# A change to a kernel

A Trainium2 kernel in raw Bass. Each change is traced through the code before it is run; then its result is given, and at the end why.

## The inputs

From the reference program:

~~~python
D_MODEL = 1024
BATCH = 1
SEQ = 512
DEPTH = 2
CTX_LEN = 256
GRID_W = 64
HEAD_DIM = 64
D_MIX = D_MODEL
GROUP_W = D_MIX // 4
Q_BLOCK = 128
ROPE_THETA = 10000.0
NORM_EPS = 1e-6
D_FF = 2816
MLA_HEADS = 4
MLA_Q_RANK = 256
MLA_KV_RANK = 128
MLA_NOPE = 64
MLA_ROPE = 32
MLA_V = 64
RWKV_HEADS = 4
RWKV_N = 64
RWKV_W_LORA = 32
RWKV_A_LORA = 32
RWKV_G_LORA = 64
RWKV_LNX_EPS = 64e-5
NA_HEADS = 4
NA_WIN_R = 8
NA_WIN_C = 16
GQA_Q_HEADS = 4
GQA_KV_HEADS = 2
MLA_COLS = MLA_Q_RANK + MLA_KV_RANK + MLA_ROPE
RWKV_COLS = 3 * GROUP_W + 2 * RWKV_W_LORA + 2 * RWKV_A_LORA + RWKV_G_LORA
NA_COLS = 3 * GROUP_W
GQA_COLS = (GQA_Q_HEADS + 2 * GQA_KV_HEADS) * HEAD_DIM
N_IN_COLS = MLA_COLS + RWKV_COLS + NA_COLS + GQA_COLS
MIX_SPLITS = [MLA_COLS, MLA_COLS + RWKV_COLS, MLA_COLS + RWKV_COLS + NA_COLS]
kernel_name = 'hybrid_parallel_group_diffusion_trunk'
~~~

The reference program's inputs, by name, type and shape:

~~~text
x: float32 [1, 512, 1024]
c: float32 [1, 1024]
ctx: float32 [1, 256, 1024]
c_ctx: float32 [1024]
w_mod: float32 [2, 1024, 9216]
b_mod: float32 [2, 9216]
norm_ffn1: float32 [2, 1024]
ffn1_w_gu: float32 [2, 1024, 5632]
ffn1_w_down: float32 [2, 2816, 1024]
norm_mix: float32 [2, 1024]
w_in: float32 [2, 1024, 2656]
w_out: float32 [2, 1024, 1024]
mla_q_norm: float32 [2, 256]
mla_kv_norm: float32 [2, 128]
mla_w_uq: float32 [2, 256, 384]
mla_w_ukv: float32 [2, 128, 512]
mla_qn: float32 [2, 96]
mla_kn: float32 [2, 96]
rwkv_shift: float32 [2, 2, 960]
rwkv_w0: float32 [2, 2, 256]
rwkv_w2: float32 [2, 2, 32, 256]
rwkv_a0: float32 [2, 2, 256]
rwkv_a2: float32 [2, 2, 32, 256]
rwkv_g2: float32 [2, 64, 256]
rwkv_k_k: float32 [2, 256]
rwkv_k_a: float32 [2, 256]
rwkv_r_k: float32 [2, 4, 64]
rwkv_lnx_g: float32 [2, 256]
rwkv_lnx_b: float32 [2, 256]
na_qn: float32 [2, 64]
na_kn: float32 [2, 64]
na_rpb: float32 [2, 4, 15, 31]
gqa_qn: float32 [2, 64]
gqa_kn: float32 [2, 64]
norm_ffn2: float32 [2, 1024]
ffn2_w_gu: float32 [2, 1024, 5632]
ffn2_w_down: float32 [2, 2816, 1024]
~~~

## The kernel

This version passes the check below. Parts that the changes do not touch are left out, as marked.

~~~python
from contextlib import ExitStack
import numpy as np
import concourse.bass as bass
from concourse import mybir
F32 = mybir.dt.float32
F32R = mybir.dt.float32r
ACT = mybir.ActivationFunctionType
ALU = mybir.AluOpType
AXX = mybir.AxisListType.X
P = 128
D_MODEL, SEQ, CTX, DEPTH, D_FF = 1024, 512, 256, 2, 2816
GRID_W, GRID_R, HEAD = 64, 8, 64
# ... lines 13 to 24 left out
CH = 64
NCH = NT // CH
G_DECAY = float(np.exp(-0.5))
MASKED = -1e30
U_QC, U_KV, U_KR, U_RW, U_WA, U_GD, U_NQ, U_NK, U_GQ, U_GK = 0, 2, 3, 4, 10, 11, 12, 14, 18, 20
# ... lines 30 to 40 left out
CONSTS = ["ident", "ones", "ones64", "center64", "rot_g", "rot_m", "ident2", "sel_sums", "spread_a", "spread_b", "spread_c"]
class Signal:
    def __init__(self, sem, first=0):
        self.sem, self.base = sem, first
    def at(self, n):
        return self.base + n
    def phase_end(self, n):
        self.base += n
def build_trunk(nc, A):
    with ExitStack() as ctx:
        start = (nc.sbuf_base + 63) // 64 * 64
        R_H = start
        R_N = R_H + KD * NT * 4
        R_G = R_N + 2 * KD * NTP * 4
# ... lines 55 to 59 left out
        def at(name, shape, off, dt=F32):
            return nc.alloc_sbuf_tensor_at(name, shape, dt, offset=off)
# ... lines 62 to 67 left out
        TOK = NT * 4
# ... lines 69 to 85 left out
        K_ = {n: const[:, i, :] for i, n in enumerate(CONSTS)}
        cols_all = tmp("cols", [P, DEPTH, NCOL])
        mod_all = tmp("mod", [P, DEPTH, 2, N_MOD])
        cols, mod = [cols_all[:, i, :] for i in range(DEPTH)], [mod_all[:, i, :, :] for i in range(DEPTH)]
        moda = tmp("moda", [P, 2, KD])
        small = tmp("small", [P, 16])
# ... lines 92 to 119 left out
        def sem(name, first=0):
            return Signal(ctx.enter_context(nc.semaphore(name)), first)
# ... lines 122 to 147 left out
        EPS, LN_Q64, LN_Q96, EPS_KK, EPS_LNX, FOLD, LN_HALF, HALF_COL, HEAD_INV, HEAD_EPS, HEAD_LNC = 0, 1, 2, 3, 4, 5, 7, 8, 9, 10, 11
# ... lines 149 to 247 left out
        def setup():
            n_setup = [0]
            with nc.Block() as block:
# ... lines 251 to 253 left out
                    sp.dma_start(cols_all[:, :, :], A["cols"]).then_inc(setup_loaded.sem, 16)
# ... lines 255 to 261 left out
                def _(pool):
# ... lines 263 to 266 left out
                    for k in range(1, KD - 1):
# ... lines 268 to 270 left out
                        pool.tensor_tensor(sum_sq[:, 0:NT], sum_sq[:, 0:NT], h_sq[:, :], ALU.add).then_inc(sq_summed.sem, 1)
# ... lines 272 to 274 left out
                def _(act):
                    act.dma_start(h[:, :, :], A["xT"]).then_inc(setup_loaded.sem, 16)
                    act.dma_start(const[:, :, :], A["consts"]).then_inc(setup_loaded.sem, 16)
                    act.dma_start(small[:, :], A["small"]).then_inc(setup_loaded.sem, 16)
                    act.wait_ge(setup_loaded.sem, 80)
                    act.activation(cond[:, 0, :], c_raw[:, :], ACT.Tanh, scale=0.5).then_inc(cond_step.sem, 1)
                    copy_cond(act, (6, 6))
                @block.vector
                def _(dve):
                    dve.memset(ps[:, 0:MOD_FIRST // FIRST_GROUP, :], 0.0).then_inc(mod_zeroed.sem, 1)
                    dve.wait_ge(cond_step.sem, 1)
                    dve.scalar_tensor_tensor(out=cond[:, 1, :], in0=cond[:, 0, :], scalar=1.0, in1=c_raw[:, :],
                                             op0=ALU.add, op1=ALU.mult).then_inc(cond_ready.sem, 1)
# ... lines 288 to 335 left out
        def shifts_lo(dve, l, part, nt, o=0):
# ... lines 337 to 340 left out
            dve.tensor_tensor(hn_lo[:, :, nt:nt + 2], shifts_of(l, part), hn_hi[:, :, nt:nt + 2].bitcast(F32),
                              ALU.subtract).then_inc(hn_lo_ready.sem, 1)
        def gained_hi(act, tile, nt):
            for span, w in tokens_of(nt):
                mm = act.activation(hn_hi[:, bass.ds(tile, 1), span].rearrange("p a t -> p (a t)"),
                                    h[:, bass.ds(tile, 1), span].rearrange("p a t -> p (a t)"), ACT.Identity,
                                    scale=moda[:, w, bass.ds(tile, 1)])
# ... lines 348 to 357 left out
        def rstd_act(act, nt, half):
            act.wait_ge(ms_ready.sem, ms_ready.at(1))
            act.activation(lnv[:, 0:nt].rearrange("p (a t) -> p a t", a=2), sum_view(nt), ACT.Ln,
                           bias=small[:, EPS:EPS + 1], scale=1.0 / D_MODEL).then_inc(ln_done.sem, 1)
            act.wait_ge(ln_done.sem, ln_done.at(1))
            act.activation(rstd[:, 0:nt], lnv[:, 0:nt], ACT.Exp, scale=-0.5,
                           bias=small[:, LN_HALF:LN_HALF + 1] if half else 0.0).then_inc(rstd_ready.sem, 1)
# ... lines 365 to 370 left out
        def sums_dve(dve, nt, half):
# ... lines 372 to 374 left out
            dve.tensor_tensor(sum_sq[:, 0:nt], sum_sq[:, 0:nt], h_sq[:, 0:nt], ALU.add).then_inc(sum_ready.sem, 1)
# ... lines 376 to 378 left out
        def square_residual(pool, s, tile, n, summed, first=False):
# ... lines 380 to 387 left out
            pool.tensor_tensor(sum_sq[:, 0:NT], sum_sq[:, 0:NT], h_sq[:, :], ALU.add).then_inc(sq_summed.sem, 1)
# ... lines 389 to 412 left out
        def ffn(l, which, nt, following, mod_plan=None, more=True, fresh=False, nxt=None):
# ... lines 414 to 419 left out
            with nc.Block() as block:
# ... lines 421 to 449 left out
                def _(act):
# ... lines 451 to 459 left out
                    def gate_up(i, half, last):
# ... lines 461 to 466 left out
                        for span, w in tokens_of(nt):
                            mm = act.activation(gate[:, span], gate[:, span], ACT.Identity,
                                                bias=gate[:, nt + w:nt + w + 1])
# ... lines 470 to 494 left out
                def _(dve):
# ... lines 496 to 505 left out
                    def gate_up(i, half, last):
# ... lines 507 to 513 left out
                        dve.scalar_tensor_tensor(out=tanh_g[:, 0:nt], in0=tanh_g[:, 0:nt], scalar=1.0, in1=gate[:, 0:nt],
                                                 op0=ALU.add, op1=ALU.mult).then_inc(silu_ready.sem, 1)
# ... lines 516 to 529 left out
                        dve.tensor_tensor(g_lo[:, bass.ds(i, 1), 0:nt].rearrange("p a t -> p (a t)"), glu[:, 0:nt],
                                          g_hi[:, bass.ds(i, 1), 0:nt].rearrange("p a t -> p (a t)").bitcast(F32),
                                          ALU.subtract).then_inc(g_lo_ready.sem, 1)
# ... lines 533 to 602 left out
        def in_proj(l, mj0):
# ... lines 604 to 607 left out
            with nc.Block() as block:
# ... lines 609 to 656 left out
                def _(dve):
# ... lines 658 to 661 left out
                    def scale(i, s):
# ... lines 663 to 703 left out
        def out_proj(l, nt, following, nxt, spread):
            pairs = KD // 2
            COND_BANKS = (4, 6)
            with nc.Block() as block:
# ... lines 708 to 734 left out
                def _(dve):
                    split_lo(dve, 0, KD, 0)
                    for k in range(KD):
                        dve.wait_ge(mix_hi_ready.sem, mix_hi_ready.at(k + 1))
                        dve.tensor_tensor(g_lo[:, k, 0:nt], mix[:, k, 0:nt], g_hi[:, k, 0:nt].bitcast(F32),
                                          ALU.subtract).then_inc(mix_lo_ready.sem, 1)
# ... lines 741 to 777 left out
        bias = tmp("bias", [P, 4, 3, 256])
# ... lines 779 to 812 left out
        def qkv(l):
# ... lines 814 to 816 left out
            slots = [psf[:, 1024 * i:1024 * i + NT] for i in range(3)]
# ... lines 818 to 837 left out
            def rope_input(eng, x):
                if x == "qr":
                    eng.wait_ge(*freed(U_QR))
                else:
                    eng.wait_ge(rope_gained.sem, rope_gained.at(1 + GAINED.index(x)))
# ... lines 843 to 849 left out
            with nc.Block() as block:
                @block.sync
                def _(sp):
                    sp.dma_start(rope[:, :, :], A["rope"]).then_inc(mix_loaded.sem, 16)
                    sp.dma_start(bias[:, :, :, :], A["bias"][l]).then_inc(mix_loaded.sem, 16)
# ... lines 855 to 857 left out
                def _(act):
                    def square(x, t):
# ... lines 860 to 862 left out
                        act.activation(hsq[b % N_HSQ][:, :], t, ACT.Square).then_inc(hsq_ready.sem, 1)
# ... lines 864 to 876 left out
                    def rstds(rows, last, n):
                        act.wait_ge(hsq_summed.sem, sums_until(last))
                        act.activation(head_ln[rows, :], sq_sums[rows, :], ACT.Ln, bias=small[rows, HEAD_EPS:HEAD_EPS + 1],
                                       scale=small[rows, HEAD_INV:HEAD_INV + 1]).then_inc(head_ln_done.sem, 1)
                        act.wait_ge(head_ln_done.sem, head_ln_done.at(n))
                        act.activation(rstd_rows[rows, :], head_ln[rows, :], ACT.Exp, scale=-0.5,
                                       bias=small[rows, HEAD_LNC:HEAD_LNC + 1]).then_inc(head_rstd_ready.sem, 1)
# ... lines 884 to 891 left out
                    act.activation(head_ln[:, :], slots[U_KV_SUM % 3], ACT.Ln, bias=small[:, EPS:EPS + 1],
                                   scale=1.0 / P).then_inc(slot_freed[U_KV_SUM % 3].sem, 1)
                    act.wait_ge(*freed(U_KV_SUM))
                    act.activation(kv_rstd[:, :], head_ln[:, :], ACT.Exp, scale=-0.5).then_inc(head_rstd_ready.sem, 1)
# ... lines 896 to 899 left out
                    act.activation(q_rope[:, :], slots[U_QR % 3], ACT.Copy, scale=col("mqr")).then_inc(slot_freed[U_QR % 3].sem, 1)
# ... lines 901 to 1037 left out
                def _(dve):
# ... lines 1039 to 1050 left out
                    def add_rotated(x, tile):
                        dve.tensor_tensor(tile[:, LAT], rot_c[:, rope_at[x] % 2, :], rot_s[:, :], ALU.add).then_inc(roped.sem, 1)
# ... lines 1053 to 1060 left out
                    def values_out(use, n, t0):
                        dve.wait_ge(proj_ready.sem, proj_ready.at(n))
                        dve.tensor_copy(v_mla[:, t0:t0 + 3, :].rearrange("p a b -> p (a b)"),
                                        slots[use % 3]).then_inc(slot_freed[use % 3].sem, 1)
# ... lines 1065 to 1103 left out
                    dve.tensor_copy(head_rstd[:, :, :].rearrange("p t c -> p (t c)"),
                                    slots[U_STATS % 3][:, 0:NTT * N_STAT]).then_inc(slot_freed[U_STATS % 3].sem, 1)
# ... lines 1106 to 1128 left out
        def attention(l, nt):
# ... lines 1130 to 1176 left out
            with nc.Block() as block:
# ... lines 1178 to 1232 left out
                def _(act):
                    def exps(n, i):
# ... lines 1235 to 1237 left out
                        if scaled_by_act(n):
                            act.activation(stats[:, b:b + 1], stats[:, 12 + b:13 + b], ACT.Copy,
                                           scale=head_rstd[:, qt, stat:stat + 1]).then_inc(max_scaled.sem, 1)
# ... lines 1241 to 1245 left out
                        act.activation(probs[:, b, 0:nk], ps_s(n, i), ACT.Exp, bias=stats[:, b:b + 1],
                                       scale=head_rstd[:, qt, stat:stat + 1],
# ... lines 1248 to 1295 left out
                def _(dve):
                    a, b = COLS["mu0"]
                    a1, b1 = COLS["mu1"]
                    dve.tensor_tensor(keep[:, :], cols[l][:, a:b], cols[l][:, a1:b1], ALU.add).then_inc(keep_ready.sem, 1)
                    dve.wait_ge(keep_ready.sem, keep_ready.at(1))
                    dve.tensor_scalar(keep[:, :], keep[:, :], -1.0, 1.0, ALU.mult, ALU.add).then_inc(keep_ready.sem, 1)
                    def largest(n, i):
# ... lines 1303 to 1305 left out
                        if has_bias(n):
                            near = ps_s(n, i)[:, 0:256]
                            dve.scalar_tensor_tensor(out=near, in0=bias[:, 2 * hp + i, (0, 1, 1, 2)[qt], :],
                                                     scalar=head_rms[:, qt, 2 * hp + i:2 * hp + i + 1], in1=near,
                                                     op0=ALU.mult, op1=ALU.add).then_inc(biased.sem, 1)
# ... lines 1311 to 1368 left out
        kk_n = tmp("kk_n", [P, 2, NT])
# ... lines 1370 to 1373 left out
        half_bias = tmp("half_bias", [P, 8])
        half_ka, ka_mid = tmp("half_ka", [P, 2]), tmp("ka_mid", [P, 2])
# ... lines 1376 to 1378 left out
        ar = at("ar", [P, 3, NT], R_G + 12 * TOK)
        bk = at("bk", [P, 2, NT], R_G + 15 * TOK)
        bk_end = at("bk_end", [P, 2, NT], R_G + 17 * TOK)
# ... lines 1382 to 1385 left out
        trans = at("trans", [P, NCH, CH], R_G + 2 * TOK)
        s_add = at("s_add", [P, NCH, CH], R_G + 3 * TOK)
        sc = at("sc", [P, UNITS, 4, CH], R_W)
        lx = at("lx", [P, UNITS, CH], R_W + 8 * TOK)
# ... lines 1390 to 1393 left out
        y_sum = [at(f"y_sum{i}", [P, NT], R_N + (2 + i) * TOK) for i in range(2)]
        kd_sum = [at(f"kd_sum{i}", [P, NT], R_N + (KD + 2 + i) * TOK) for i in range(2)]
        p_step = sem("pool_step")
        v_step = sem("vector_step")
        a_step = sem("scalar_step")
        tanh_done, kk_raw = sem("tanh_done"), sem("kk_raw")
        sums_ready, rsq_ready = sem("head_sums_ready"), sem("head_rsqrt_ready")
# ... lines 1401 to 1407 stand in the diff
        mv_ready, mv_copied, w_ready, w_copied = sem("mv_ready"), sem("mv_copied"), sem("w_ready"), sem("w_copied")
        chunk_ready, reff_ready, yloc_copied, trans_ready, sadd_copied = (
            sem("chunk_products"), sem("r_eff_ready"), sem("y_loc_copied"), sem("trans_ready"), sem("s_add_copied"))
        state_ready, state_mm, y_ready, round_done = (sem("state_ready"), sem("state_product"), sem("y_ready"),
                                                      sem("round_done"))
        fin_ps, fin_v, fin_a = sem("final_products"), sem("final_vector"), sem("final_scalar")
        def rwkv(l, nt, following):
            ROUNDS = [(hp, d) for hp in range(2) for d in range(2)]
            SEGS = (LAT, CTXT)
            K_OF, R_OF, V_OF = U_RW + 2, U_RW, U_RW + 4
            slots = [psf[:, i * 1024:i * 1024 + NT] for i in range(4)]
            GROUPS, LEVELS = 3, 6
            UG = UNITS // GROUPS
            CTX_CH = list(range(SEQ // CH, NCH))
            LAT_CH = list(range(SEQ // CH))
            ORDER = [CTX_CH + LAT_CH, CTX_CH[::-1] + LAT_CH[::-1]]
            hr = lambda j: slice(64 * j, 64 * j + 64)
            by_chunk = lambda bank: ps[:, bank:bank + 2, 0:NTT * CH].rearrange("p b (t c) -> p t b c", c=CH)
            chunked = lambda x: x.rearrange("p (t b c) -> p t b c", b=2, c=CH)
            spans = ((0, 512), (512, NT))
            def sum_decays(dve, r):
                dve.wait_ge(gate_parts.sem, gate_parts.at(3 * r + 1))
                if r >= 1:
# ... lines 1431 to 1449 stand in the diff
                if d == 0:
                    link(eng.tensor_copy(kd_sum[hp][:, :], f[1][:, :]))
                else:
                    link(eng.tensor_tensor(kd_sum[hp][:, :], kd_sum[hp][:, :], f[1][:, :], ALU.add))
                eng.wait_ge(exps_out.sem, exps_out.at(5 * r + 1))
                eng.tensor_tensor(ar[:, 0, :], ar[:, 0, :], kk_n[:, hp, :], ALU.mult)
                eng.wait_ge(exps_out.sem, exps_out.at(5 * r + 2))
                eng.tensor_tensor(rho, rho, u[:, R_OF + hp, :], ALU.mult)
                eng.wait_ge(exps_out.sem, exps_out.at(5 * r + 3))
                link(eng.tensor_tensor(bk[:, 1, :], bk[:, 0, :], f[1][:, :], ALU.mult))
                eng.tensor_tensor(bk[:, 0, :], bk[:, 0, :], f[2][:, :], ALU.mult).then_inc(features.sem, 1)
# ... lines 1461 to 1466 stand in the diff
                @block.sync
                def _(sp):
                    sp.dma_start(lora[:, :], A["lora"][l]).then_inc(lora_loaded.sem, 16)
# ... lines 1470 to 1474 left out
                def _(act):
                    own = [0]
                    def link(ins):
# ... lines 1478 to 1484 stand in the diff
                        act.activation(a_mv[:, :, 64:128], slots[2].rearrange("p (a b) -> p a b", b=64),
                                       ACT.Copy).then_inc(mv_copied.sem, 1)
                    def gate_tanhs(r):
                        hp, d = ROUNDS[r]
                        for i in range(2):
                            act.wait_ge(lora_ready.sem, lora_ready.at(2 * r + i + 1))
# ... lines 1491 to 1496 stand in the diff
                        act.wait_ge(gate_tanh.sem, gate_tanh.at(2 * r + 2))
                        act.wait_ge(gate_parts.sem, gate_parts.at(3 * r + 1))
                        act.activation(f[0][:, :], f[1][:, :], ACT.Identity, scale=0.5, bias=half).then_inc(gate_parts.sem, 1)
# ... lines 1500 to 1505 stand in the diff
                        if r >= 1:
                            act.wait_ge(nat_turned.sem, nat_turned.at(4 * r))
# ... lines 1508 to 1516 stand in the diff
                    def copy_natural(r):
                        for i in range(4):
                            act.wait_ge(nat_turned.sem, nat_turned.at(4 * r + i + 1))
                            src = slots[2 + i % 2]
                            if i == 1:
                                dst = a_mv[:, :, 0:64]
                                src = src.rearrange("p (a b) -> p a b", b=64)
# ... lines 1524 to 1539 stand in the diff
                        if r + 1 < len(ROUNDS):
                            gate_tanhs(r + 1)
                        copy_mv(r)
                        if r + 1 < len(ROUNDS):
                            decays(r + 1)
                        for g in range(GROUPS):
                            gs = slice(g * UG, (g + 1) * UG)
                            act.wait_ge(w_ready.sem, w_ready.at(GROUPS * r + g + 1))
                            act.activation(neg_w[:, gs, :], ps[:, 2 + g, :].rearrange("p (a b) -> p a b", b=P),
                                           ACT.Copy, scale=-1.0).then_inc(w_copied.sem, 1)
# ... lines 1550 to 1554 left out
                        for i in range(NCH - 1):
                            act.wait_ge(state_mm.sem, state_mm.at(r * (NCH - 1) + i + 1))
                            act.activation(state[:, (i + 1) % 2, :], ps[:, 2 + i % 2, 0:CH], ACT.Copy).then_inc(state_ready.sem, 1)
# ... lines 1558 to 1560 left out
                    for hp in range(2):
                        act.wait_ge(fin_ps.sem, fin_ps.at(3 + hp))
                        act.activation(f[2 + hp][:, :], slots[1 - hp], ACT.Square).then_inc(fin_a.sem, 1)
                    for hp in range(2):
                        act.wait_ge(fin_ps.sem, fin_ps.at(5 + 2 * hp))
                        link(act.activation(f[2 + hp][:, :], slots[1 - hp], ACT.Ln, bias=small[:, EPS_LNX:EPS_LNX + 1],
                                            scale=1.0 / HEAD))
                        act.activation(f[2 + hp][:, :], f[2 + hp][:, :], ACT.Exp, scale=-0.5).then_inc(fin_a.sem, 1)
                @block.tensor
                def _(pe):
                    def low_rank(r):
                        hp, d = ROUNDS[r]
                        for i in range(2):
# ... lines 1574 to 1577 left out
                            mm.then_inc(lora_ready.sem, 1)
                    def turns(r):
                        hp = ROUNDS[r][0]
                        for i in range(4):
# ... lines 1582 to 1585 left out
                            if i == 2:
                                pe.wait_ge(features_end.sem, features_end.at(r + 1))
                            src = (u[:, V_OF + hp, :], ar[:, 0, :], bk_end[:, 0, :], bk_end[:, 1, :])[i]
                            for tt in range(NTT):
                                t = slice(tt * P, (tt + 1) * P)
                                mm = pe.transpose(slots[2 + i % 2][:, t], src[:, t], K_["ident"])
                            mm.then_inc(nat_turned.sem, 1)
                    def score_tile(r, tt):
                        if tt == 0:
                            pe.wait_ge(features.sem, features.at(r + 1))
# ... lines 1596 to 1599 left out
                            pe.wait_ge(wkv_masked.sem, wkv_masked.at(r * NTT + tt - 1))
                        for i in range(2):
                            for j, b in ((0, 0), (1, 1), (0, 1), (1, 0)):
                                c = slice(tt * P + b * CH, tt * P + (b + 1) * CH)
# ... lines 1604 to 1617 stand in the diff
                    for r, (hp, d) in enumerate(ROUNDS):
                        pe.wait_ge(wkv_masked.sem, wkv_masked.at((r + 1) * NTT))
                        pe.wait_ge(nat_copied.sem, nat_copied.at(4 * r + 4))
                        X0, M0, S0 = r * GROUPS * LEVELS, r * GROUPS * (LEVELS - 1), r * GROUPS * (LEVELS - 1)
                        for li in range(LEVELS):
                            for g in range(GROUPS):
# ... lines 1624 to 1631 left out
                                for i in range(UG):
                                    n = g * UG + i
                                    for b in range(2):
                                        mm = pe.matmul(ps[hr(b), 6 + q % 2, i * CH:(i + 1) * CH], sc[hr(b), n, 0, :],
                                                       K_["ident"][hr(b), hr(b)] if li == 0 else x_inv[hr(b), n, :],
# ... lines 1637 to 1649 left out
                            if li == 1:
                                if r + 1 < len(ROUNDS):
                                    pe.wait_ge(gate_tanh.sem, gate_tanh.at(2 * (r + 1) + 2))
# ... lines 1653 to 1705 left out
                        for i, c in enumerate(ORDER[d]):
                            pe.wait_ge(state_ready.sem, state_ready.at(r * NCH + i + 1))
                            if i < NCH - 1:
                                for j in range(2):
                                    mm = pe.matmul(ps[hr(j), 2 + i % 2, 0:CH], trans[hr(j), c, :], state[hr(j), i % 2, :],
# ... lines 1711 to 1715 left out
                            for j in range(2):
                                mm = pe.matmul(slots[0][hr(j), c * CH:(c + 1) * CH], state[hr(j), i % 2, :],
                                               r_eff[hr(j), c * CH:(c + 1) * CH], start=True, stop=True)
                            if i == NCH - 1:
                                mm.then_inc(y_ready.sem, 1)
                            if i + 1 < NCH - 1:
# ... lines 1722 to 1724 left out
                        if r + 1 < len(ROUNDS):
                            turns(r + 1)
                    def wide(out, w, x):
                        for a, e in spans:
# ... lines 1729 to 1734 stand in the diff
                    wide(slots[1], K_["center64"], y_sum[0])
                    pe.wait_ge(round_done.sem, round_done.at(4))
                    wide(slots[0], K_["center64"], y_sum[1])
                    for hp in range(2):
                        pe.wait_ge(fin_a.sem, fin_a.at(hp + 1))
                        pe.wait_ge(fin_v.sem, fin_v.at(5 + hp))
                        wide(slots[1 - hp], K_["ones64"], f[2 + hp])
                        pe.wait_ge(fin_v.sem, fin_v.at(3 + hp))
                        wide(slots[2 + hp], lora[0:64, 256 + hp * P:256 + (hp + 1) * P], u[0:64, U_GD, :])
                @block.vector
                def _(dve):
                    own = [0]
                    def link(ins):
                        own[0] += 1
# ... lines 1749 to 1772 stand in the diff
                        for tt in range(NTT):
                            bank = score_bank(tt)
                            dve.wait_ge(wkv_scores.sem, wkv_scores.at(r * NTT + tt + 1))
                            dve.tensor_tensor(sc[:, 2 * tt:2 * tt + 2, :, :].rearrange("p n a b -> p n (a b)"),
                                              ps[:, bank:bank + 2, 0:4 * CH],
                                              masks[:, d:d + 1, 0:4, :].rearrange("p o a b -> p o (a b)").broadcast_to(
                                                  [P, 2, 4 * CH]), ALU.mult).then_inc(wkv_masked.sem, 1)
                    mask_scores(0)
                    for r, (hp, d) in enumerate(ROUNDS):
                        dve.wait_ge(wkv_masked.sem, wkv_masked.at((r + 1) * NTT))
                        M0, S0 = r * GROUPS * (LEVELS - 1), r * GROUPS * (LEVELS - 1)
                        eye = K_["ident2"][:, 0:CH].rearrange("p (a b) -> p a b", a=1).broadcast_to([P, UG, CH])
                        def mask(i):
                            return masks[:, d, i:i + 1, :].broadcast_to([P, UG, CH])
                        for g in range(GROUPS):
# ... lines 1788 to 1790 left out
                            link(dve.tensor_tensor(x_inv[:, gs, :], ps[:, 6 + g % 2, 0:UG * CH].rearrange("p (a b) -> p a b", b=CH),
                                                   mask(4), ALU.mult))
                            dve.tensor_tensor(xt_inv[:, gs, :], xt_inv[:, gs, :], eye, ALU.add)
                            dve.tensor_tensor(x_inv[:, gs, :], x_inv[:, gs, :], eye, ALU.add).then_inc(x_ready.sem, 1)
                        for li in range(1, LEVELS):
# ... lines 1796 to 1803 left out
                            for g in range(GROUPS):
# ... lines 1805 to 1810 left out
                                dve.tensor_tensor(xt_inv[:, gs, :], xt_inv[:, gs, :],
                                                  ps[:, 3 + g, 0:UG * CH].rearrange("p (a b) -> p a b", b=CH),
                                                  ALU.subtract).then_inc(x_ready.sem, 1)
                        dve.memset(state[:, 0, :], 0.0).then_inc(state_ready.sem, 1)
                        if r == len(ROUNDS) - 1:
                            dve.wait_ge(exps_out.sem, exps_out.at(5 * r + 5))
                            dve.wait_ge(features.sem, features.at(r + 1))
                            for k in range(2):
                                dve.scalar_tensor_tensor(out=f[4 + k][:, :], in0=u[:, R_OF + k, :], scalar=col("rk", k),
                                                         in1=kd_sum[k][:, :], op0=ALU.mult, op1=ALU.mult).then_inc(fin_v.sem, 1)
# ... lines 1821 to 1823 left out
                        dve.wait_ge(exps_out.sem, exps_out.at(5 * r + 5))
                        link(dve.tensor_tensor(trans[:, :, :], i2, cd, ALU.mult))
                        dve.wait_ge(chunk_ready.sem, chunk_ready.at(2 * r + 1))
                        dve.tensor_tensor(trans[:, :, :].rearrange("p (t b) c -> p t b c", b=2), by_chunk(2),
                                          trans[:, :, :].rearrange("p (t b) c -> p t b c", b=2),
                                          ALU.add).then_inc(trans_ready.sem, 1)
                        dve.wait_ge(chunk_ready.sem, chunk_ready.at(2 * r + 2))
                        dve.tensor_tensor(chunked(r_eff), by_chunk(6), chunked(ar[:, 1 + r % 2, :]), ALU.add).then_inc(reff_ready.sem, 1)
# ... lines 1832 to 1835 left out
                        if d == 0:
                            dve.tensor_tensor(y_sum[hp][:, :], slots[0], y_loc[:, :], ALU.add).then_inc(round_done.sem, 1)
                        else:
                            link(dve.tensor_tensor(y_loc[:, :], slots[0], y_loc[:, :], ALU.add))
                            dve.tensor_tensor(y_sum[hp][:, :], y_sum[hp][:, :], y_loc[:, :],
                                              ALU.add).then_inc(round_done.sem, 1)
                        dve.wait_ge(round_done.sem, round_done.at(r + 1))
                    def gained(hp):
                        dve.wait_ge(fin_a.sem, fin_a.at(1 + hp))
                        dve.tensor_scalar(f[hp][:, :], slots[1 - hp], col("lg", hp), None, ALU.mult).then_inc(fin_v.sem, 1)
                    def bonus(hp):
                        dve.wait_ge(fin_ps.sem, fin_ps.at(1 + hp))
                        dve.tensor_tensor(f[4 + hp][:, :], slots[2 + hp], u[:, V_OF + hp, :], ALU.mult).then_inc(fin_v.sem, 1)
# ... lines 1849 to 1852 left out
                    for hp in range(2):
                        dve.wait_ge(fin_v.sem, fin_v.at(5 + hp))
                        dve.wait_ge(fin_a.sem, fin_a.at(3 + hp))
                        link(dve.tensor_tensor(f[hp][:, :], f[hp][:, :], f[2 + hp][:, :], ALU.mult))
                        dve.wait_ge(fin_v.sem, fin_v.at(3 + hp))
                        link(dve.scalar_tensor_tensor(out=f[hp][:, :], in0=f[hp][:, :], scalar=col("lb", hp),
                                                      in1=f[4 + hp][:, :], op0=ALU.add, op1=ALU.add))
                        dve.wait_ge(fin_ps.sem, fin_ps.at(6 + 2 * hp))
                        dve.tensor_tensor(mix[:, 2 + hp, :], f[hp][:, :], slots[2 + hp], ALU.mult).then_inc(fin_v.sem, 1)
                    own_v[0] = own[0]
                @block.gpsimd
                def _(pool):
                    own = [0]
                    def link(ins):
# ... lines 1867 to 1878 stand in the diff
                         (x_ready, 4 * GROUPS * LEVELS), (mv_ready, 4), (mv_copied, 4), (w_ready, 4 * GROUPS), (w_copied, 4 * GROUPS),
                         (chunk_ready, 8), (reff_ready, 4), (yloc_copied, 4), (trans_ready, 4), (sadd_copied, 4),
                         (state_ready, 4 * NCH), (state_mm, 4 * (NCH - 1)), (y_ready, 4), (round_done, 4),
                         (fin_ps, 8), (fin_v, 8), (fin_a, 4)):
# ... lines 1883 to 1977 left out
def constants():
# ... lines 1979 to 1983 left out
        at = offset
# ... lines 1985 to 2009 left out
    small = np.zeros((P, 16), f)
    small[:, 0:5] = np.array([1e-6, np.log(HEAD ** -0.5), np.log(MLA_D ** -0.5), 1e-12, 64e-5])
    small[[0, 32, 64, 96], 5] = 1
    small[[1, 33, 65, 97], 6] = 1
# ... lines 2014 to 2041 left out
        before = (i[:, None] < i[None, :]) if d == 0 else (i[:, None] > i[None, :])
# ... lines 2043 to 2064 left out
~~~

## The check

Each version is built for the chip and then run in the instruction-level simulator with its race detector on. The run must end, and the outputs must be finite and agree with the reference within bounds. A version can fail by a data race, a semaphore race, a deadlock, NaN or inf, wrong values, a read of memory that it has not written, or a refusal by the build. The simulator fills memory that was never written with NaN and refuses most reads of bytes that still belong to an earlier tile. The race detector takes semaphore waits and drains, with what follows from them, as order. Queue order serves between TensorE's matmuls and transposes, except in the row-tile case below; on another engine it does not order a compute instruction's write after an earlier compute instruction's read, whatever the distance. It also counts as data races, when nothing orders them, two engines on one PSUM bank and 32-partition quadrant, reads included; two matmuls from different row tiles of one tiling mode into one bank and quadrant; and two Pool instructions in which different Q7 cores both read or both write the same 16 partitions, the cores being counted from each operand's start partition. A wait on an engine's compute instruction covers its earlier compute instructions. Most reads of SBUF or PSUM bytes last written under another tensor's name are refused, padding included.

## Change 1, to the kernel above

~~~diff
--- before.py
+++ after.py
@@ -1401,7 +1401,8 @@
         lora_ready, gate_tanh, exps_in, exps_out = sem("lora_ready"), sem("gate_tanh"), sem("exp_args"), sem("exp_done")
         gate_parts, decay_summed = sem("gate_parts"), sem("decay_summed")
         lora_loaded, scan_loaded = sem("lora_loaded"), sem("scan_loaded")
-        features, features_end = sem("features"), sem("features_to_end")
+        features, features_end, rest_ready = sem("features"), sem("features_to_end"), sem("rest_ready")
+        halves_ready, kk_squared = sem("halves_ready"), sem("kk_squared")
         nat_turned, nat_copied = sem("nat_turned"), sem("nat_copied")
         wkv_scores, wkv_masked = sem("wkv_scores"), sem("wkv_masked")
         lx_ready, lx_masked, step_ready, x_ready = sem("lx_ready"), sem("lx_masked"), sem("inv_step"), sem("x_ready")
@@ -1431,19 +1432,19 @@
                     dve.wait_ge(exps_out.sem, exps_out.at(5 * r))
                 dve.tensor_tensor_scan(f[3][:, :], scan_ones[:, :], f[2][:, :], 0.0, ALU.mult,
                                        ALU.add).then_inc(decay_summed.sem, 1)
-            def feature_products(eng, link, r, before_keys=None):
+            def feature_products(eng, link, r):
                 hp, d = ROUNDS[r]
                 rho = ar[:, 1 + r % 2, :]
                 c3 = lambda x: x[:, :].rearrange("p (a b) -> p a b", b=CH)
                 eng.wait_ge(decay_summed.sem, decay_summed.at(r + 1))
+                if r == 2:
+                    eng.wait_ge(kk_raw.sem, kk_raw.at(4))
                 total = f[3][:, CH - 1::CH].rearrange("p (a b) -> p a b", b=1).broadcast_to([P, NCH, CH])
                 link(eng.tensor_tensor(f[4][:, :], f[3][:, :], f[2][:, :], ALU.subtract))
                 mm = eng.tensor_tensor(c3(f[5]), total, c3(f[3]), ALU.subtract)
                 if d == 1:
                     mm = eng.tensor_tensor(c3(f[6]), total, c3(f[4]), ALU.subtract)
                 mm.then_inc(exps_in.sem, 1)
-                if before_keys:
-                    before_keys()
                 eng.wait_ge(gate_parts.sem, gate_parts.at(3 * r + 3))
                 eng.tensor_tensor(f[2][:, :], f[0][:, :], kk_n[:, hp, :], ALU.mult)
                 link(eng.tensor_tensor(f[1][:, :], f[1][:, :], u[:, K_OF + hp, :], ALU.mult))
@@ -1461,6 +1462,43 @@
                 eng.wait_ge(exps_out.sem, exps_out.at(5 * r + 4))
                 link(eng.tensor_tensor(bk_end[:, 1, :], bk_end[:, 0, :], f[1][:, :], ALU.mult))
                 eng.tensor_tensor(bk_end[:, 0, :], bk_end[:, 0, :], f[2][:, :], ALU.mult).then_inc(features_end.sem, 1)
+            def first_features(dve, link):
+                rho = ar[:, 1, :]
+                dve.wait_ge(gate_tanh.sem, gate_tanh.at(1))
+                dve.tensor_scalar(f[2][:, :], f[0][:, :], 0.5, 0.5, ALU.mult, ALU.add).then_inc(gate_parts.sem, 1)
+                sum_decays(dve, 0)
+                dve.wait_ge(gate_tanh.sem, gate_tanh.at(2))
+                dve.tensor_scalar(f[0][:, :], f[1][:, :], 0.5, 0.5, ALU.mult, ALU.add).then_inc(gate_parts.sem, 1)
+                dve.wait_ge(decay_summed.sem, decay_summed.at(1))
+                dve.tensor_tensor(f[4][:, :], f[3][:, :], f[2][:, :], ALU.subtract).then_inc(exps_in.sem, 1)
+                dve.wait_ge(gate_parts.sem, gate_parts.at(2))
+                dve.wait_ge(halves_ready.sem, halves_ready.at(3))
+                dve.tensor_scalar(f[1][:, :], f[1][:, :], half_ka[:, 0:1], ka_mid[:, 0:1], ALU.mult,
+                                  ALU.add).then_inc(gate_parts.sem, 1)
+                dve.wait_ge(gate_parts.sem, gate_parts.at(3))
+                link(dve.tensor_tensor(f[1][:, :], f[1][:, :], u[:, K_OF, :], ALU.mult))
+                dve.wait_ge(rsq_ready.sem, rsq_ready.at(1))
+                dve.tensor_tensor(kk_n[:, 0, :], kk_n[:, 0, :], y_sum[0][:, :], ALU.mult).then_inc(kk_raw.sem, 1)
+                dve.wait_ge(exps_out.sem, exps_out.at(2))
+                dve.tensor_tensor(rho, rho, u[:, R_OF, :], ALU.mult)
+                dve.wait_ge(kk_raw.sem, kk_raw.at(3))
+                dve.wait_ge(exps_in.sem, exps_in.at(1))
+                link(dve.tensor_tensor(f[2][:, :], f[0][:, :], kk_n[:, 0, :], ALU.mult))
+                dve.wait_ge(exps_out.sem, exps_out.at(3))
+                dve.tensor_tensor(ar[:, 0, :], ar[:, 0, :], kk_n[:, 0, :], ALU.mult)
+                link(dve.tensor_tensor(bk[:, 1, :], bk[:, 0, :], f[1][:, :], ALU.mult))
+                dve.tensor_tensor(bk[:, 0, :], bk[:, 0, :], f[2][:, :], ALU.mult).then_inc(features.sem, 1)
+                dve.wait_ge(rsq_ready.sem, rsq_ready.at(2))
+                dve.tensor_tensor(kk_n[:, 1, :], kk_n[:, 1, :], y_sum[1][:, :], ALU.mult).then_inc(kk_raw.sem, 1)
+            def first_ends(pool, link):
+                c3 = lambda x: x[:, :].rearrange("p (a b) -> p a b", b=CH)
+                total = f[3][:, CH - 1::CH].rearrange("p (a b) -> p a b", b=1).broadcast_to([P, NCH, CH])
+                pool.wait_ge(features.sem, features.at(1))
+                pool.tensor_tensor(c3(f[5]), total, c3(f[3]), ALU.subtract).then_inc(rest_ready.sem, 1)
+                link(pool.tensor_copy(kd_sum[0][:, :], f[1][:, :]))
+                pool.wait_ge(exps_out.sem, exps_out.at(4))
+                link(pool.tensor_tensor(bk_end[:, 1, :], bk_end[:, 0, :], f[1][:, :], ALU.mult))
+                pool.tensor_tensor(bk_end[:, 0, :], bk_end[:, 0, :], f[2][:, :], ALU.mult).then_inc(features_end.sem, 1)
             def score_bank(tt):
                 return 4 + 2 * (tt % 2)
             with nc.Block() as block:
@@ -1478,7 +1516,7 @@
                         own[0] += 1
                         ins.then_inc(a_step.sem, 1)
                         act.wait_ge(a_step.sem, a_step.at(own[0]))
-                    link(act.activation(u[0:64, U_WA, :], u[0:64, U_WA, :], ACT.Tanh))
+                    act.activation(u[0:64, U_WA, :], u[0:64, U_WA, :], ACT.Tanh).then_inc(tanh_done.sem, 1)
                     act.activation(u[0:64, U_GD, :], u[0:64, U_GD, :], ACT.Tanh, scale=0.5).then_inc(tanh_done.sem, 1)
                     def copy_mv(r):
                         act.wait_ge(mv_ready.sem, mv_ready.at(r + 1))
@@ -1491,6 +1529,8 @@
                             c = 4 * i + 2 * d + hp
                             act.activation(f[i][:, :], slots[i], ACT.Tanh, scale=0.5,
                                            bias=half_bias[:, c:c + 1]).then_inc(gate_tanh.sem, 1)
+                        if r == 0:
+                            return
                         half = small[:, HALF_COL:HALF_COL + 1]
                         act.wait_ge(gate_tanh.sem, gate_tanh.at(2 * r + 1))
                         act.activation(f[2][:, :], f[0][:, :], ACT.Identity, scale=0.5, bias=half).then_inc(gate_parts.sem, 1)
@@ -1500,6 +1540,10 @@
                         act.wait_ge(gate_parts.sem, gate_parts.at(3 * r + 2))
                         act.activation(f[1][:, :], f[1][:, :], ACT.Identity, scale=half_ka[:, hp:hp + 1],
                                        bias=ka_mid[:, hp:hp + 1]).then_inc(gate_parts.sem, 1)
+                    def key_norm(hp):
+                        act.wait_ge(sums_ready.sem, sums_ready.at(hp + 1))
+                        link(act.activation(y_sum[hp][:, :], slots[2 + hp], ACT.Ln, bias=small[:, EPS_KK:EPS_KK + 1]))
+                        act.activation(y_sum[hp][:, :], y_sum[hp][:, :], ACT.Exp, scale=-0.5).then_inc(rsq_ready.sem, 1)
                     def decays(r):
                         hp, d = ROUNDS[r]
                         before, through, rest = (f[4], f[3], f[5]) if d == 0 else (f[5], f[6], f[4])
@@ -1508,9 +1552,10 @@
                         act.wait_ge(exps_in.sem, exps_in.at(r + 1))
                         act.activation(ar[:, 0, :], before[:, :], ACT.Exp, scale=-G_DECAY).then_inc(exps_out.sem, 1)
                         act.activation(ar[:, 1 + r % 2, :], through[:, :], ACT.Exp, scale=-G_DECAY).then_inc(exps_out.sem, 1)
+                        act.activation(bk[:, 0, :], through[:, :], ACT.Exp, scale=G_DECAY).then_inc(exps_out.sem, 1)
                         if r == 0:
-                            act.wait_ge(kk_raw.sem, kk_raw.at(4))
-                        act.activation(bk[:, 0, :], through[:, :], ACT.Exp, scale=G_DECAY).then_inc(exps_out.sem, 1)
+                            key_norm(1)
+                            act.wait_ge(rest_ready.sem, rest_ready.at(1))
                         act.activation(bk_end[:, 0, :], rest[:, :], ACT.Exp, scale=-G_DECAY).then_inc(exps_out.sem, 1)
                         act.activation(chunk_decay[:, r % 2, :], f[3][:, CH - 1::CH], ACT.Exp,
                                        scale=-G_DECAY).then_inc(exps_out.sem, 1)
@@ -1524,16 +1569,10 @@
                             else:
                                 dst = (v_rw, None, b_nat, k_nat)[i][:, :, :].rearrange("p a b -> p (a b)")
                             act.activation(dst, src, ACT.Copy).then_inc(nat_copied.sem, 1)
-                    for hp in range(2):
-                        act.wait_ge(kk_raw.sem, kk_raw.at(hp + 1))
-                        act.activation(bk[:, hp, :], kk_n[:, hp, :], ACT.Square).then_inc(rsq_ready.sem, 1)
+                    act.wait_ge(halves_ready.sem, halves_ready.at(3))
                     gate_tanhs(0)
                     act.preload_act_table_set("natural_log_exp_and_others")
-                    for hp in range(2):
-                        act.wait_ge(sums_ready.sem, sums_ready.at(hp + 1))
-                        link(act.activation(bk[:, hp, :], slots[2 + hp], ACT.Ln, bias=small[:, EPS_KK:EPS_KK + 1]))
-                    for hp in range(2):
-                        act.activation(bk[:, hp, :], bk[:, hp, :], ACT.Exp, scale=-0.5).then_inc(rsq_ready.sem, 1)
+                    key_norm(0)
                     decays(0)
                     copy_natural(0)
                     for r, (hp, d) in enumerate(ROUNDS):
@@ -1604,14 +1643,15 @@
                                 mm = pe.matmul(ps[hr(b), score_bank(tt) + j, i * P:(i + 1) * P], bk[hr(j), i, c],
                                                ar[hr(j), 0:2 + r % 2:1 + r % 2, c], start=True, stop=True)
                         mm.then_inc(wkv_scores.sem, 1)
-                    pe.wait_ge(tanh_done.sem, tanh_done.at(2))
+                    pe.wait_ge(tanh_done.sem, tanh_done.at(1))
                     pe.wait_ge(lora_loaded.sem, lora_loaded.at(16))
                     low_rank(0)
                     for hp in range(2):
-                        pe.wait_ge(rsq_ready.sem, rsq_ready.at(hp + 1))
+                        pe.wait_ge(kk_squared.sem, kk_squared.at(hp + 1))
                         for a, e in spans:
-                            mm = pe.matmul(slots[2 + hp][:, a:e], K_["ones64"], bk[:, hp, a:e], start=True, stop=True)
+                            mm = pe.matmul(slots[2 + hp][:, a:e], K_["ones64"], y_sum[hp][:, a:e], start=True, stop=True)
                         mm.then_inc(sums_ready.sem, 1)
+                    pe.wait_ge(rsq_ready.sem, rsq_ready.at(2))
                     for tt in range(NTT):
                         score_tile(0, tt)
                     turns(0)
@@ -1729,6 +1769,7 @@
                             mm = pe.matmul(out[:, a:e], w, x[:, a:e], start=True, stop=True)
                         mm.then_inc(fin_ps.sem, 1)
                     pe.wait_ge(sadd_copied.sem, sadd_copied.at(4))
+                    pe.wait_ge(tanh_done.sem, tanh_done.at(3))
                     for hp in range(2):
                         pe.wait_ge(fin_v.sem, fin_v.at(hp + 1))
                         wide(slots[2 + hp], K_["ones64"], f[4 + hp])
@@ -1749,24 +1790,18 @@
                         ins.then_inc(v_step.sem, 1)
                         dve.wait_ge(v_step.sem, v_step.at(own[0]))
                     a, b = COLS["w0"][0], COLS["a0"][1]
-                    link(dve.tensor_scalar(half_bias[:, :], cols[l][:, a:b], 0.5, None, ALU.mult))
+                    dve.tensor_scalar(half_bias[:, :], cols[l][:, a:b], 0.5, None, ALU.mult).then_inc(halves_ready.sem, 1)
                     a, b = COLS["ka"]
-                    link(dve.tensor_scalar(half_ka[:, :], cols[l][:, a:b], 0.5, None, ALU.mult))
-                    link(dve.tensor_scalar(ka_mid[:, :], cols[l][:, a:b], -0.5, 1.0, ALU.mult, ALU.add))
+                    dve.tensor_scalar(half_ka[:, :], cols[l][:, a:b], 0.5, None, ALU.mult).then_inc(halves_ready.sem, 1)
+                    dve.tensor_scalar(ka_mid[:, :], cols[l][:, a:b], -0.5, 1.0, ALU.mult, ALU.add).then_inc(halves_ready.sem, 1)
                     for hp in range(2):
                         dve.tensor_scalar(kk_n[:, hp, :], u[:, K_OF + hp, :], col("kk", hp), None,
                                           ALU.mult).then_inc(kk_raw.sem, 1)
-                    dve.wait_ge(tanh_done.sem, tanh_done.at(1))
+                    dve.wait_ge(tanh_done.sem, tanh_done.at(2))
                     dve.tensor_scalar(u[0:64, U_GD, :], u[0:64, U_GD, :], 0.5, 0.5, ALU.mult,
                                       ALU.add).then_inc(tanh_done.sem, 1)
-                    def scale_keys():
-                        for hp in range(2):
-                            dve.wait_ge(rsq_ready.sem, rsq_ready.at(2 + hp + 1))
-                            dve.tensor_tensor(kk_n[:, hp, :], kk_n[:, hp, :], bk[:, hp, :], ALU.mult).then_inc(kk_raw.sem, 1)
-                        dve.wait_ge(kk_raw.sem, kk_raw.at(4))
                     dve.wait_ge(scan_loaded.sem, scan_loaded.at(16))
-                    sum_decays(dve, 0)
-                    feature_products(dve, link, 0, scale_keys)
+                    first_features(dve, link)
                     dve.wait_ge(mix_loaded.sem, mix_loaded.at(16))
                     def mask_scores(r):
                         d = ROUNDS[r][1]
@@ -1867,12 +1902,16 @@
                         own[0] += 1
                         ins.then_inc(p_step.sem, 1)
                         pool.wait_ge(p_step.sem, p_step.at(own[0]))
+                    for hp in range(2):
+                        pool.wait_ge(kk_raw.sem, kk_raw.at(hp + 1))
+                        pool.tensor_tensor(y_sum[hp][:, :], kk_n[:, hp, :], kk_n[:, hp, :], ALU.mult).then_inc(kk_squared.sem, 1)
+                    first_ends(pool, link)
                     for r in range(1, len(ROUNDS)):
                         feature_products(pool, link, r)
                     own_p[0] = own[0]
-            LINKS_A = 1 + 2 + 2
+            LINKS_A = 2 + 2
             for x, n in ((lora_loaded, 16), (scan_loaded, 16), (mix_loaded, 16), (a_step, LINKS_A), (v_step, own_v[0]), (p_step, own_p[0]),
-                         (tanh_done, 2), (kk_raw, 4), (rsq_ready, 4), (sums_ready, 2), (lora_ready, 8), (gate_tanh, 8),
+                         (tanh_done, 3), (rest_ready, 1), (halves_ready, 3), (kk_squared, 2), (kk_raw, 4), (rsq_ready, 2), (sums_ready, 2), (lora_ready, 8), (gate_tanh, 8),
                          (gate_parts, 12), (decay_summed, 4), (exps_in, 4), (exps_out, 20), (features, 4), (features_end, 4), (nat_turned, 16), (nat_copied, 16),
                          (wkv_scores, 4 * NTT), (wkv_masked, 4 * NTT), (lx_ready, 4 * GROUPS * LEVELS),
                          (lx_masked, 4 * GROUPS * (LEVELS - 1)), (step_ready, 4 * GROUPS * (LEVELS - 1)),
~~~

### Trace

1. The hunks, in order.
- Names: adds semaphores `rest_ready`, `halves_ready`, `kk_squared`.
- `feature_products`: loses `before_keys`, gains a wait on `kk_raw` 4 at r == 2.
- New `first_features` (DVE; f[0..4], ar, bk, kk_n) and `first_ends` (Pool; f[5], kd_sum[0], bk_end).
- ACT: the WA tanh increments `tanh_done` instead of a link; `gate_tanhs(0)` returns after its tanhs; `key_norm` uses y_sum and slots 2/3 (banks 4–7); `decays(0)` places `key_norm(1)` and a `rest_ready` wait before the fourth Exp; the squares leave ACT.
- PE: waits `tanh_done` 1, `kk_squared`, `rsq_ready` 2, and `tanh_done` 3 near the end; sums read y_sum.
- DVE: setup links become `halves_ready`; GD waits `tanh_done` 2; round 0 is replaced.
- Pool: squares into y_sum, then `first_ends`.
- Totals: LINKS_A, `tanh_done`, `rsq_ready` and the new semaphores.

2. Totals at the phase end. ACT links were one tanh, two early Ln, two final Ln; the tanh link is gone, so 2 + 2. `own_v` and `own_p` are counted at build. `tanh_done`: WA, GD, DVE = 3. `rsq_ready`: two `key_norm` calls = 2. `halves_ready` 3, `kk_squared` 2, `rest_ready` 1, `kk_raw` 2 + 2. `gate_parts`: three by DVE in round 0 and nine by ACT = 12. `exps_out` keeps five per round. `exps_in`, `features` and `features_end` keep one per round. All agree.

3. Can different increments meet a `tanh_done` wait? ACT posts 1 and 2 on a strict FIFO engine. DVE posts 3 only after `dve.wait_ge(tanh_done.sem, tanh_done.at(2))`. PE's wait for 1 therefore means the WA tanh, which is what `low_rank` needs by its name; its operand lines 1574 to 1577 are left out. The GD gate is read by the final `wide(... u[0:64, U_GD, :])`, after PE's wait for 3. This closes.

4. The key norm for hp = 0. DVE writes kk_n[0] (`kk_raw` 1); Pool waits 1 and squares it into y_sum[0] (`kk_squared` 1); PE waits and sums into slot 2 (`sums_ready` 1); ACT waits, links the Ln into y_sum[0], then Exp in place (`rsq_ready` 1); DVE waits and rewrites kk_n[0]. ACT's overwrite of y_sum[0] follows PE's read by `sums_ready`, and DVE's overwrite of kk_n[0] follows Pool's read through the same chain. For hp = 1 the values are 2, 2, 2, 2 and `kk_raw` 4. Each byte of y_sum is first written under that name by Pool over [P, NT], before PE reads it.

5. Does y_sum hold something live that early? The offsets are `R_N + (2 + i) * TOK`. What else occupies those bytes stands in left-out lines. y_sum[0] was already written at the end of round 0 and y_sum[1] at the end of round 2, so tensors needed through all rounds cannot sit there. Nothing printed shows an early occupant.

6. `first_features` by hand. `gate_tanh` 1: f[2] from f[0], `gate_parts` 1. `sum_decays(dve, 0)` waits 1, so the next write of f[0] follows the read of f[0]. The f[0] write posts 2. f[4] = f[3] − f[2] follows the wait on `decay_summed` 1 and posts `exps_in` 1. The rewrite of f[1] follows waits on `gate_parts` 2 (its earlier read by the f[0] operation) and `halves_ready` 3 (half_ka, ka_mid). `gate_parts` 3, then a linked product with the keys.

7. Is f[2] overwritten while still read? Its readers are the scan (`decay_summed` 1 waited) and f[4] (`dve.wait_ge(exps_in.sem, exps_in.at(1))` stands just before the write). The same place waits `kk_raw` 3, so kk_n[0] is complete. rho waits `exps_out` 2; ar[0] and bk[1] wait 3. The bk[1] product is linked before bk[0] is overwritten. `features` 1 is on the bk[0] product and covers the earlier ar products.

8. Does the crossing of ACT, DVE and Pool deadlock? ACT: tanhs, `key_norm(0)`, then `exps_in` 1, which DVE posts before it waits on `rsq_ready` 1. ACT posts `exps_out` 1 to 3, runs `key_norm(1)` (PE and Pool need only kk_raw 2), then waits `rest_ready`. DVE reaches `features` 1 with `exps_out` 3; Pool then writes f[5] and posts `rest_ready`; ACT posts 4; Pool finishes bk_end. PE's `rsq_ready` 2 comes from `key_norm(1)`. The chain has no cycle.

9. PSUM: `score_bank` alternates 4 and 6, the banks of slots 2 and 3. ACT's Ln of slot 3 might have collided with score tile 0, but `pe.wait_ge(rsq_ready.sem, rsq_ready.at(2))` stands before the tiles. While ACT reads slot 2 (banks 4, 5), PE may write slot 3 (6, 7): other banks. Slots 0 and 1 are read by the tanhs, and `features` 1 depends on `gate_tanh` 2.

10. Pool and later rounds. `first_ends` reads f[1], f[2], f[3] after `features` 1. bk_end[1] is linked before bk_end[0] is overwritten. In `feature_products` r = 1, f[4] and f[5] are overwritten after Pool's `exps_out` 4 wait, past both ACT reads. kd_sum[0] was linked, so its r = 1 add is ordered. kk_n[0] is known to Pool through `features` 1; kk_n[1] at r = 2 through the new `kk_raw` 4 wait.

11. ACT's `gate_tanhs(1)` overwrites f[0] to f[2]. Before it, `copy_natural(0)` waits `nat_turned` 4, and PE's turn i = 2 waits `features_end` 1, Pool's last read of f[2]. DVE's reads precede `features` 1. `gate_parts` 4 is thus after DVE's waits on 1 to 3. `sum_decays` r = 1 rewrites f[3] after `exps_out` 5; Pool's f[3] read precedes 4 through `rest_ready`. Closed.

12. WAR on DVE's own reads of y_sum. y_sum[0] is rewritten at the end of round 0, after `kk_raw` 3 was waited. For y_sum[1] DVE never waits on `kk_raw` 4 itself; does distance alone serve? No: Pool waits 4 at r = 2, posts `features` 3, PE waits that before its scores, and DVE waits `wkv_scores` before round 2's end. The order follows from waits.

13. Operands: Pool touches only SBUF. ACT and PE may use PSUM as here. The two pointer scalars of `half_ka`/`ka_mid` come from like `tmp` tiles. The formulas match the removed ACT ones: 0.5·x + 0.5, and half_ka·x + ka_mid. half_bias is guarded by ACT's `halves_ready` 3 wait. For d == 0 the roles stay f[4], f[3], f[5].

14. Weighing: no fault was met in the printed lines. The riskiest new accesses are the early use of y_sum, whose neighbours are partly left out, and the later rewrite of y_sum[1], closed by `eng.wait_ge(kk_raw.sem, kk_raw.at(4))`. The forecast is a pass.

Verdict before the run: it passes the check (chance of passing: 82 in 100).

### Result

The version passed the check. It also gave the right result on a Trainium2 chip.

## Why change 1 passed

A near version failed with a semaphore race:

~~~text
SemaphoreRace: Activation (I-6073) increments semaphore 195:head_rsqrt_ready from 2 to 3 and is not ordered after PE (I-6332)'s wait for it >= 2, which can be met by Pool (I-10074) (incremented it to 2) and also by this update: on hardware the wait may pass after either.
~~~

From that version to this one:

~~~diff
--- before.py
+++ after.py
@@ -1403,5 +1403,5 @@
         lora_loaded, scan_loaded = sem("lora_loaded"), sem("scan_loaded")
         features, features_end, rest_ready = sem("features"), sem("features_to_end"), sem("rest_ready")
-        halves_ready = sem("halves_ready")
+        halves_ready, kk_squared = sem("halves_ready"), sem("kk_squared")
         nat_turned, nat_copied = sem("nat_turned"), sem("nat_copied")
         wkv_scores, wkv_masked = sem("wkv_scores"), sem("wkv_masked")
@@ -1478,5 +1478,5 @@
                 dve.wait_ge(gate_parts.sem, gate_parts.at(3))
                 link(dve.tensor_tensor(f[1][:, :], f[1][:, :], u[:, K_OF, :], ALU.mult))
-                dve.wait_ge(rsq_ready.sem, rsq_ready.at(3))
+                dve.wait_ge(rsq_ready.sem, rsq_ready.at(1))
                 dve.tensor_tensor(kk_n[:, 0, :], kk_n[:, 0, :], y_sum[0][:, :], ALU.mult).then_inc(kk_raw.sem, 1)
                 dve.wait_ge(exps_out.sem, exps_out.at(2))
@@ -1489,5 +1489,5 @@
                 link(dve.tensor_tensor(bk[:, 1, :], bk[:, 0, :], f[1][:, :], ALU.mult))
                 dve.tensor_tensor(bk[:, 0, :], bk[:, 0, :], f[2][:, :], ALU.mult).then_inc(features.sem, 1)
-                dve.wait_ge(rsq_ready.sem, rsq_ready.at(4))
+                dve.wait_ge(rsq_ready.sem, rsq_ready.at(2))
                 dve.tensor_tensor(kk_n[:, 1, :], kk_n[:, 1, :], y_sum[1][:, :], ALU.mult).then_inc(kk_raw.sem, 1)
             def first_ends(pool, link):
@@ -1648,9 +1648,9 @@
                     low_rank(0)
                     for hp in range(2):
-                        pe.wait_ge(rsq_ready.sem, rsq_ready.at(hp + 1))
+                        pe.wait_ge(kk_squared.sem, kk_squared.at(hp + 1))
                         for a, e in spans:
                             mm = pe.matmul(slots[2 + hp][:, a:e], K_["ones64"], y_sum[hp][:, a:e], start=True, stop=True)
                         mm.then_inc(sums_ready.sem, 1)
-                    pe.wait_ge(rsq_ready.sem, rsq_ready.at(4))
+                    pe.wait_ge(rsq_ready.sem, rsq_ready.at(2))
                     for tt in range(NTT):
                         score_tile(0, tt)
@@ -1905,5 +1905,5 @@
                     for hp in range(2):
                         pool.wait_ge(kk_raw.sem, kk_raw.at(hp + 1))
-                        pool.tensor_tensor(y_sum[hp][:, :], kk_n[:, hp, :], kk_n[:, hp, :], ALU.mult).then_inc(rsq_ready.sem, 1)
+                        pool.tensor_tensor(y_sum[hp][:, :], kk_n[:, hp, :], kk_n[:, hp, :], ALU.mult).then_inc(kk_squared.sem, 1)
                     first_ends(pool, link)
                     for r in range(1, len(ROUNDS)):
@@ -1912,5 +1912,5 @@
             LINKS_A = 2 + 2
             for x, n in ((lora_loaded, 16), (scan_loaded, 16), (mix_loaded, 16), (a_step, LINKS_A), (v_step, own_v[0]), (p_step, own_p[0]),
-                         (tanh_done, 3), (rest_ready, 1), (halves_ready, 3), (kk_raw, 4), (rsq_ready, 4), (sums_ready, 2), (lora_ready, 8), (gate_tanh, 8),
+                         (tanh_done, 3), (rest_ready, 1), (halves_ready, 3), (kk_squared, 2), (kk_raw, 4), (rsq_ready, 2), (sums_ready, 2), (lora_ready, 8), (gate_tanh, 8),
                          (gate_parts, 12), (decay_summed, 4), (exps_in, 4), (exps_out, 20), (features, 4), (features_end, 4), (nat_turned, 16), (nat_copied, 16),
                          (wkv_scores, 4 * NTT), (wkv_masked, 4 * NTT), (lx_ready, 4 * GROUPS * LEVELS),
~~~

The easiest place to break was the count that hands the key norm from engine to engine. In the near version Pool's squares and ACT's `key_norm` both incremented `rsq_ready`. PE waited on it with `rsq_ready.at(hp + 1)` before each sum. ACT's first increment needs only `sums_ready` 1, which PE posts after square 0. So Pool's second square and ACT's Exp for hp = 0 were unordered, and either could bring the count to 2. The message says this of PE's wait for >= 2: Pool's increment can meet it, and so can Activation's. PE could then read `y_sum[1]` before Pool had squared it. The message names `head_rsqrt_ready`, the name given to `rsq_ready`.

Here Pool posts `.then_inc(kk_squared.sem, 1)` and PE waits `kk_squared.at(hp + 1)`, so only Pool's in-order squares meet that wait. `rsq_ready` is left to ACT alone: 1 and 2 come from `key_norm(0)` and `key_norm(1)` in order, DVE waits for 1 and 2, and PE for 2. The phase total is 2 for each. The rule is that only one set of increments may meet a wait; here that asks that an increment that the wait does not count be ordered after that wait or after the increments that it counts.

The trace in hindsight. The forecast was right. Step 4 decided it: it follows kk_raw, kk_squared, sums_ready and rsq_ready for hp = 0 with one incrementing engine per wait. It does not say that sharing `rsq_ready` between Pool and ACT would race; step 3 asks that question only of `tanh_done`. Step 2's totals recount correctly: 2 for `rsq_ready`, 2 for `kk_squared`, 3 for `tanh_done`, 12 for `gate_parts`, 4 for LINKS_A. Step 9 has one slip: slot 3 is banks 6 and 7, while score tile 0 writes banks 4 and 5 (`score_bank(tt) + j`), so the tile that ACT's Ln of slot 3 could have met is tile 1; the wait on `rsq_ready` 2 stands before all tiles, so its conclusion holds. Step 5 rested on left-out lines for early occupants of the y_sum bytes; the clean simulator run settles that doubt for the check. Step 3 left the `low_rank` operand open, and the run settles that too.

To carry over. When work moves to another engine, list for each semaphore every engine that increments it, and check that each value someone waits for can be met by only one set of increments; a matching phase total does not show this.
